# A change to a kernel

A Trainium2 kernel in raw Bass. Each change is traced through the code before it is run; then its result is given, and at the end why.

## The inputs

From the reference program:

~~~python
D_MODEL = 1024
BATCH = 1
SEQ = 256
DEPTH = 1
CHUNK = 64
GLA_HEADS = 4
GLA_DK = 64
GLA_DV = 128
GLA_GATE_RANK = 16
GLA_TAU = 16.0
ATT_HEADS = 8
ATT_DH = 64
IDX_HEADS = 8
IDX_DH = 32
TOPK_MAX = 256
Q_BLOCK = CHUNK
REL_BUCKETS = 32
REL_MAX_DIST = 128
N_GROUPS = 4
EXPERTS_PER_GROUP = 8
N_EXPERTS = N_GROUPS * EXPERTS_PER_GROUP
EXPERT_TOPK = 2
D_EXPERT = 128
EPS = 1e-6
GLA_QK_W = GLA_HEADS * GLA_DK
GLA_V_W = GLA_HEADS * GLA_DV
ATT_W = ATT_HEADS * ATT_DH
IDX_Q_W = IDX_HEADS * IDX_DH
SPLITS = (GLA_QK_W, GLA_QK_W, GLA_V_W, GLA_V_W, GLA_GATE_RANK, ATT_W, ATT_W, ATT_W, IDX_Q_W, IDX_DH, IDX_HEADS, D_MODEL, D_MODEL)
D_IN = 2 * GLA_QK_W + 2 * GLA_V_W + GLA_GATE_RANK + 3 * ATT_W + IDX_Q_W + IDX_DH + IDX_HEADS + 2 * D_MODEL
HEAD_DIM = 64
N_HEADS_FOX = 8
N_HEADS_DIL = 8
D_FOX = N_HEADS_FOX * HEAD_DIM
D_DIL = N_HEADS_DIL * HEAD_DIM
D_MIX = D_FOX + D_DIL
D_PROJ = 3 * D_FOX + 3 * D_DIL + N_HEADS_FOX
BLOCK = 128
ROPE_THETA = 10000.0
NEG = -1e30
def setup_inputs(seed=0):
    out = dict(first_inputs(seed))
    for name, value in second_inputs(seed + 1).items():
        if name != "x":
            out[name + "_2"] = value
    return out
def setup_inputs(seed=0):
    import zlib
    import numpy as np
    out = dict(_drawn_inputs(seed))
    spreads = {}
    factors = {'g_gla': 3.052,
     'g_q': 8.0,
     'g_k': 4.145,
     'b_re': 8.0,
     'q_norm_fox_2': 4.034,
     'q_norm_dil_2': 3.678,
     'k_norm_dil_2': 3.412,
     'out_norm_fox_2': 10.774,
     'out_norm_dil_2': 11.099,
     'b_router_group_2': 15.439,
     'b_router_expert_2': 27.009,
     'norm_ffn_2': 5.396}
    for name, (base, spread) in spreads.items():
        noise = np.random.default_rng([zlib.crc32(name.encode()), seed]).standard_normal(out[name].shape)
        drawn = base * np.exp(spread * noise) if base else spread * noise
        out[name] = jnp.asarray(drawn.astype(out[name].dtype))
    for name, factor in factors.items():
        out[name] = (out[name] * factor).astype(out[name].dtype)
    return out
~~~

## The kernel

This version passes the check below. Parts that the changes do not touch are left out, as marked.

~~~python
from contextlib import ExitStack
import numpy as np
import concourse.bass as bass
from concourse import mybir
F32 = mybir.dt.float32
I32 = mybir.dt.int32
ALU = mybir.AluOpType
ACT = mybir.ActivationFunctionType
AX = mybir.AxisListType
P = 128
T, D = 256, 1024
TT = T // P
# ... lines 13 to 20 left out
NE, NG, EPG = 32, 4, 8
NR_COLS = NG + NE
F1, F2 = 128, 512
EPS = 1e-6
NEG = -1e30
PICKED = -3e38
NEVER = 3e38
SLOTS = 32
NOWHERE = 4 * T
EG = 4
NGRP = NE // EG
RING = 6
SLOT = 4096
QA, KA, VA, RA, AL, QB, KB, VB, QI, KI, WI, GA, GB = (
    0, 256, 512, 1024, 1536, 1552, 2064, 2576, 3088, 3344, 3376, 3384, 4408)
R_MIX, R_FFN, R_MIX2, R_FFN2, R_OFOX, R_ODIL, R_GLA, R_GQ, R_GK, R_FQ, R_FK = (
    0, 8, 16, 24, 32, 36, 40, 41, 42, 43, 44)
NROWS = 45
C_ID, C_AFTER, C_BEFORE, C_ONES, C_UPTO, C_IOTA, C_CHUNK, C_COS, C_SIN, C_TOK, C_FOLD, C_ADM = (
# ... lines 40 to 45 left out
def shape_constants():
    c = np.zeros((P, NCONST1), np.float32)
    i, j = np.arange(P)[:, None], np.arange(P)[None, :]
    c[:, C_ID:C_ID + P] = i == j
    c[:, C_AFTER:C_AFTER + P] = (i > j) & (i // CHUNK == j // CHUNK)
# ... lines 51 to 57 stand in the diff
    inv = (1.0 / np.power(np.float32(10000.0), np.arange(0, DH, 2, dtype=np.float32) / np.float32(DH))).astype(np.float32)
    t, s = np.arange(T)[:, None], np.arange(T)[None, :]
    ang = np.arange(T, dtype=np.float32)[:, None] * inv[None, :]
# ... lines 61 to 82 left out
def program(nc, a, out):
    with ExitStack() as ctx:
# ... lines 85 to 90 left out
        x_sb = xx[:, 0:TT * D].rearrange("p (t d) -> p t d", t=TT)
        xnT = xx[:, TT * D:SLOT].rearrange("p (k t) -> p k t", k=KD)
# ... lines 93 to 96 left out
        b_route = sb("b_route", [P, 2, NR_COLS])
# ... lines 98 to 101 left out
        posm = sb("posm", [P, TT, NE + 2 * EG])
# ... lines 103 to 169 left out
        junk = [kb3(12, TT, D), xs]
        lg = [kb(at, TT * NR_COLS).rearrange("p (t n) -> p t n", t=TT) for at in (20, 16)]
        sel = [kb(at, TT * NE).rearrange("p (t n) -> p t n", t=TT) for at in (21, 16.5)]
        route_g = [kb(at, TT * 2 * 16).rearrange("p (t i n) -> p t i n", t=TT, i=2) for at in (22, 16.75)]
        route_e = [kb(at, TT * 2 * 40).rearrange("p (t i n) -> p t i n", t=TT, i=2) for at in (23, 17)]
        route_m = [kb(at, TT * 2 * 8).rearrange("p (t i n) -> p t i n", t=TT, i=2) for at in (24, 17.75)]
        route_t = [kb(at, TT * NG).rearrange("p (t n) -> p t n", t=TT) for at in (25, 17.875)]
        rows = kb(72, P)
        ps = ctx.enter_context(nc.psum_tensor("ps", [P, 8 * 512], F32))
        def bank(b, n=512, o=0):
            return ps[:, b * 512 + o:b * 512 + o + n]
# ... lines 181 to 198 left out
        s_dve = sem("dve_step")
# ... lines 200 to 208 left out
        s_sq = sem("norm_sums")
        s_ms = sem("means")
        s_rt = sem("roots")
        s_xs = sem("norm_scaled")
        s_rs = sem("norm_factors")
        s_ntp = sem("norm_transposed")
# ... lines 215 to 258 left out
        s_fo = sem("forget_product_out")
# ... lines 260 to 268 left out
        s_xn = sem("residual_added")
# ... lines 270 to 277 left out
        s_rl = sem("router_logits")
        s_rexp_in = sem("router_exp_in")
        s_rexp = sem("router_exp")
        s_sel = sem("routed")
        s_cnt = sem("expert_counts")
        s_pos = sem("route_positions")
# ... lines 284 to 309 left out
        ident = const[:, C_ID:C_ID + P]
        ones = const[:, C_ONES:C_ONES + P]
# ... lines 312 to 325 left out
        S_BLK2 = S_MOE1 - 7
        CH2_WO = 6
        ORDER_IN2 = (3, 4, 0, 1, 2, 5)
        S_MOE2 = S_BLK2 + 8
        FIRST1 = [S_MOE1, S_MOE1 + 1, S_MOE1 + 2, -3, -1, -2]
        FIRST2 = [S_MOE2, S_MOE2 + 1, -5, S_MOE2 + 2, S_MOE2 + 3, -2, S_MOE2 + 4, -1, S_MOE2 + 5, S_MOE2 + 6, -3, -4]
        AHEAD1 = {2: [S_MOE1 + 3 + n for n in range(3)], 3: [-5, S_MOE1 + 6, S_MOE1 + 7], 4: [-3, -1, -2],
                  5: [S_MOE1 + 8 + n for n in range(3)]}
        LOOP1, LOOP2 = S_MOE1 - 7, S_MOE2 - 5
        TURNS1, TURNS2 = 3 * NGRP // RING, 3 * NE // RING
        ORDER2 = [(j, kind) for j in range(EG) for kind in "gud"]
# ... lines 337 to 346 left out
        def _(sp):
            sp.dma_start(const[:, C_ID:C_ID + P], a["shape_const"][:, C_ID:C_ID + P]).then_inc(s_id, 16)
            for tt in range(TT):
                sp.dma_start(x_sb[:, tt, :], a["x"][0][tt * P:(tt + 1) * P, :]).then_inc((s_x, s_x1)[tt], 16)
# ... lines 351 to 391 left out
            first = [sp.alloc_register(f"sp_first{b}") for b in (0, 1)]
# ... lines 393 to 415 left out
            q1 = sp.snap(sp.snap(done) * TURNS1)
# ... lines 417 to 422 left out
            def load_moe2(n, g, s, q):
                j, kind = ORDER2[n]
                e = g * EG + j if isinstance(g, int) else sp.snap(g * EG + j)
                w = a[{"g": "w_gate_2", "u": "w_up_2", "d": "w_down_2"}[kind]][0][bass.ds(e, 1)]
                dst = slot3(s, F2 // P, D) if kind == "d" else slot3(s, KD, F2)
                w = w.rearrange("o (p k) f -> (o p) k f", p=P)
                if isinstance(g, int) and n == 9:
                    load(s, q, whole(dst[:, KD // 2:], w[:, KD // 2:]))
                else:
                    load(s, q, whole(dst, w))
            for n in (2, 0, 1, 3, 4):
                load_moe2(n, 0, FIRST2[n], q1)
            sp.wait_ge(s_fsc, 8)
            load_moe2(5, 0, FIRST2[5], q1)
            sp.wait_ge(s_flg, 16)
            sp.wait_ge(s_dlg, 16)
            load_moe2(7, 0, FIRST2[7], q1)
            sp.wait_ge(s_dpv, 8)
            load_moe2(10, 0, FIRST2[10], q1)
            w_half = a["w_gate_2"][0][EG - 1].rearrange("(p k) f -> p k f", p=P)[:, 0:KD // 2]
            sp.dma_start(half_w, w_half).then_inc(s_half, 16)
            for n in (6, 8):
                load_moe2(n, 0, FIRST2[n], q1)
            sp.wait_ge(s_pos, 2)
            sp.wait_ge(s_xs, 6)
            for n in (11, 9):
                load_moe2(n, 0, FIRST2[n], q1)
            sp.reg_mov(rounds[1], 1)
            sp.reg_mov(first[1], 1)
            with sp.Fori(0, rounds[1]) as r:
                with sp.Fori(first[1], NGRP) as g:
                    q = sp.snap(q1 + r * TURNS2 + g * 2)
                    for n in range(12):
                        load_moe2(n, g, LOOP2 + n, q)
# ... lines 457 to 461 left out
            sp.dma_start(out[:, 0:512].rearrange("(t p) d -> p t d", p=P), x_sb[:, :, 0:512]).then_inc(s_out, 16)
# ... lines 463 to 470 stand in the diff
        x_rstd = stat[:, 174:176]
        m8 = stat[:, 112:120]
        m16 = stat[:, 112:128].rearrange("p (t n) -> p t n", t=TT)
# ... lines 474 to 525 left out
        N_SMALL = 16 * len(SMALL)
        NTP0 = (0, 4, 12, 16)
# ... lines 528 to 533 stand in the diff
            elif m % 2 == 1:
                eng.wait_ge(s_xn, 2 * (m - 1) + 2 * tt + 2)
# ... lines 536 to 539 left out
        def _(pool):
# ... lines 541 to 550 left out
            for tt in range(TT):
                nk = P * (tt + 1)
                pool.wait_ge(s_mask, tt + 1)
                pool.tensor_tensor(bm[tt], bm[tt], pick_mask[:, tt:tt + 1, 0:nk].broadcast_to([P, AH, nk]),
                                   ALU.add).then_inc(s_bm, 1)
# ... lines 556 to 609 left out
        def _(act):
            act.dma_start(gcol[:, 0:KD], a["g_mix"][0].rearrange("(p k) -> p k", p=P)).then_inc(s_gain, 16)
            def root(n):
                act.wait_ge(s_ms, n)
                act.activation(st_r, st_a, ACT.Sqrt).then_inc(s_rt, 1)
            def warm_root(i):
                act.activation(warm[:, 1 + i:2 + i], warm[:, 0:1], ACT.Sqrt)
            def out_sums(i, tt, normalised):
                act.wait_ge(s_on, normalised)
                act.activation(junk_o[i][:, tt, :], o_tm[i][:, tt, :], ACT.Square,
                               accum_out=st_a[:, 2 * i + tt:2 * i + tt + 1]).then_inc(s_osq, 1)
# ... lines 621 to 625 left out
            def both_attentions():
                for i in range(8 + 1):
                    if i < 8:
                        tt, m = PAIRS[i]
                        nk = NKV[tt]
                        for e in range(2):
# ... lines 632 to 634 left out
                            act.activation(p, p, ACT.Exp, scale=-1.0, bias=negmax[:, c:c + 1],
                                           accum_out=rsum[:, c:c + 1]).then_inc(s_fex, 1)
# ... lines 637 to 643 left out
                    if i < 8:
                        for e in range(2):
# ... lines 646 to 648 left out
                            act.activation(p, p, ACT.Exp, scale=-1.0, bias=d_negmax[:, c:c + 1],
                                           accum_out=d_rsum[:, c:c + 1]).then_inc(s_dex, 1)
# ... lines 651 to 653 left out
            def norm(m, row):
# ... lines 655 to 659 left out
                def squares():
                    for tt in range(TT):
                        x_ready(act, m, tt)
                        act.activation((junk[0] if m == 0 else junk2)[:, tt, :], x_sb[:, tt, :], ACT.Square,
                                       accum_out=st_a[:, tt:tt + 1]).then_inc(s_sq, 1)
# ... lines 665 to 668 left out
                for k in (4, 5, 6, 7) if m == 0 else (0, 1, 4, 5):
                    act.wait_ge(s_ntp, NTP0[m] + k // 2 + 1)
                    act.activation((x_T if m == 0 else xnT)[:, k, :], bank(norm_bank(m) + k // 2, T, (k % 2) * T), ACT.Copy,
                                   scale=gcol[:, row + k:row + k + 1]).then_inc(s_nev_a, 1)
                if m > 0:
                    squares()
                    root(ROOTS[f"x{m}"])
# ... lines 676 to 690 stand in the diff
                if m == 1:
                    for tt in range(TT):
                        act.wait_ge(s_xs, 3 + tt)
                        act.dma_start(xs_dram[tt * P:(tt + 1) * P, :], xs[:, tt, :]).then_inc(s_xd, 16)
            def sparse_attention():
                for i in range(8 + 1):
                    if i < 8:
                        tt, m = PAIRS[i]
                        nk = NKV[tt]
                        for e in range(2):
# ... lines 701 to 703 left out
                            act.activation(p, p, ACT.Exp, scale=-1.0, bias=negmax[:, c:c + 1],
                                           accum_out=rsum[:, c:c + 1]).then_inc(s_ex, 1)
                    if i >= 1:
# ... lines 707 to 710 left out
                        act.activation(two(probT, nw), two(bank(2 * (i % 2)), nw), ACT.Copy).then_inc(s_pT, 1)
            def moe(b):
# ... lines 713 to 726 left out
                def group2(n):
                    for j in range(EG):
                        u1 = act.snap(n * EG + (j + 1))
                        gate(u1, j)
                        if j == 0:
                            act.wait_ge(s_ptp[1], act.snap(n + 1))
                            act.wait_ge(s_scat, act.snap(n * EG + 2))
                            act.activation(pick_T2[:, 0:2 * T], bank(4), ACT.Copy).then_inc(s_pkT[1], 1)
# ... lines 735 to 795 left out
            for n in range(3):
# ... lines 797 to 799 left out
                if n == 0:
                    act.wait_ge(s_go, 1)
                    for i in range(2):
                        act.activation(og.rearrange("p t (n i e) -> p t n i e", n=2, i=2)[:, :, :, i],
                                       bank(6 + i).rearrange("p (t n e) -> p t n e", t=TT, n=2),
                                       ACT.Copy).then_inc(s_gog, 1)
                    root(ROOTS["gla"])
                if n == 1:
                    act.wait_ge(s_gtp, 1)
                    act.activation(gla_T, tiles4(4), ACT.Copy, scale=gcol[:, R_GLA:R_GLA + 1]).then_inc(s_gT, 1)
            act.wait_ge(s_mask, 2)
            act.wait_ge(s_htp, 1)
            act.activation(qT, tiles4(4), ACT.Copy, scale=gcol[:, R_GQ:R_GQ + 1]).then_inc(s_hT_a, 1)
            sparse_attention()
            act.wait_ge(s_otp, 1)
            act.activation(att_T, tiles4(4), ACT.Copy).then_inc(s_oT, 1)
# ... lines 816 to 819 left out
            act.activation(lg[0], lg[0], ACT.Exp).then_inc(s_rexp, 1)
            moe(0)
# ... lines 822 to 828 stand in the diff
                if n == 0:
                    act.wait_ge(s_fz, 2)
# ... lines 831 to 835 left out
                if n == 1:
                    act.wait_ge(s_fc, 1)
                    act.wait_ge(s_clr, 64)
                    for p0, e in ((96, 0), (32, 1)):
                        act.activation(aug_l2[p0:p0 + AH, e],
                                       bank(4, T)[p0:p0 + AH].unsqueeze(1).broadcast_to([AH, AH // 2, T]),
                                       ACT.Copy).then_inc(s_aug, 1)
# ... lines 843 to 870 left out
        def _(dve):
            done = [0]
            def step(ins):
                done[0] += 1
                ins.then_inc(s_dve, 1)
                dve.wait_ge(s_dve, done[0])
            def note(ins):
                done[0] += 1
                ins.then_inc(s_dve, 1)
            def rstd(name, n, width):
                dve.tensor_scalar(st_a, st_a, 4.0 / width, 4 * EPS, ALU.mult, ALU.add).then_inc(s_ms, 1)
                dve.wait_ge(s_rt, ROOTS[name])
                dve.wait_ge(s_ms, ROOTS[name])
                step(dve.reciprocal(st_y, st_r))
                step(dve.tensor_tensor(st_z, st_a, st_y, ALU.mult))
                step(dve.scalar_tensor_tensor(out=st_z, in0=st_z, scalar=-1.0, in1=st_y, op0=ALU.mult, op1=ALU.mult))
                step(dve.scalar_tensor_tensor(out=st_y, in0=st_z, scalar=3.0, in1=st_y, op0=ALU.add, op1=ALU.mult))
            def norm(m, row):
                if m == 0:
# ... lines 890 to 894 left out
                    dve.wait_ge(s_sq, 2)
# ... lines 896 to 900 left out
                    dve.tensor_copy(x_rstd, st_y[:, 0:TT]).then_inc(s_diag, 1)
# ... lines 902 to 904 left out
                    for k in (0, 4):
                        dve.tensor_tensor(xnT[:, k:k + 4, :], x_T[:, k:k + 4, :],
                                          bank(5, T).unsqueeze(1).broadcast_to([P, 4, T]), ALU.mult).then_inc(s_xs, 1)
# ... lines 908 to 911 left out
                for k in (2, 3, 6, 7):
                    dve.wait_ge(s_ntp, NTP0[m] + k // 2 + 1)
                    dve.tensor_scalar(xnT[:, k, :], bank(norm_bank(m) + k // 2, T, (k % 2) * T), gcol[:, row + k:row + k + 1], None,
                                      ALU.mult).then_inc(s_nev_d, 1)
                if m > 0:
# ... lines 917 to 935 stand in the diff
                rstd(name, g, n)
                xv = x.rearrange("p (g n) -> p g n", n=n)
                return dve.tensor_tensor(xv, xv, st_y[:, 0:g].unsqueeze(2).broadcast_to([P, g, n]), ALU.mult)
            def sparse_attention(beside):
                for i in range(8):
# ... lines 941 to 945 left out
                    for e in range(2):
                        c = 8 * tt + 2 * m + e
                        dve.tensor_tensor_reduce(out=prob[i % 2][:, e * T:e * T + nk], in0=bank(4 + e, nk),
                                                 in1=bm[tt][:, 2 * m + e, :], scale=-1.0, scalar=NEVER, op0=ALU.add,
                                                 op1=ALU.min, accum_out=negmax[:, c:c + 1]).then_inc(s_lg, 1)
# ... lines 951 to 979 left out
            def both_attentions():
                for i in range(8):
# ... lines 982 to 986 left out
                    for e in range(2):
                        c = 8 * tt + 2 * m + e
                        dve.tensor_tensor_reduce(out=f_prob[i % 2][:, e * T:e * T + nk], in0=bank(4, nk, e * T),
                                                 in1=const2[:, C2_CAUSAL + tt * T:C2_CAUSAL + tt * T + nk], scale=-1.0,
                                                 scalar=NEVER, op0=ALU.add, op1=ALU.min,
                                                 accum_out=negmax[:, c:c + 1]).then_inc(s_flg, 1)
# ... lines 993 to 997 left out
                    for e in range(2):
                        c = 8 * tt + 2 * m + e
                        dve.tensor_tensor_reduce(out=d_prob[i % 2][:, e * T:e * T + nk], in0=bank(5 + e, nk),
                                                 in1=const2[:, C2_DILMASK + tt * T:C2_DILMASK + tt * T + nk],
                                                 scale=-1.0, scalar=NEVER, op0=ALU.add, op1=ALU.min,
                                                 accum_out=d_negmax[:, c:c + 1]).then_inc(s_dlg, 1)
# ... lines 1004 to 1011 left out
            def pick_slots(b, c0, i=0):
                shape = [P, TT, EG, SLOTS]
                iota = const[:, C_IOTA:C_IOTA + SLOTS].unsqueeze(1).unsqueeze(1).broadcast_to(shape)
                dve.tensor_tensor((pick2 if b == 1 else picks[i]).rearrange("p t (j s) -> p t j s", j=EG),
                                  posm[:, :, group_columns(c0)].unsqueeze(3).broadcast_to(shape), iota,
                                  ALU.is_equal).then_inc(s_pick[b], 1)
# ... lines 1018 to 1034 left out
            def clear_route(b):
# ... lines 1036 to 1038 left out
                    dve.sem_inc(s_ysb_d[b], 1)
                note(dve.memset(route_g[b][:, :, :, :], NEG))
# ... lines 1041 to 1085 stand in the diff
                step(dve.tensor_reduce(st_a[:, TT:2 * TT], comb[:, :, 0:NE], AX.X, ALU.add))
                step(dve.tensor_tensor(st_a[:, 0:TT], st_a[:, 0:TT], st_a[:, TT:2 * TT], ALU.mult))
                step(dve.reciprocal(st_a[:, 0:TT], st_a[:, 0:TT]))
                step(dve.tensor_tensor(comb[:, :, 0:NE], comb[:, :, 0:NE],
                                       st_a[:, 0:TT].unsqueeze(2).broadcast_to([P, TT, NE]), ALU.mult))
                step(dve.tensor_copy(comb[:, :, NE:], comb[:, :, 0:EG]))
# ... lines 1092 to 1097 stand in the diff
                dve.tensor_copy(nround[0:1, b:b + 1], st_a[0:1, 5:6]).then_inc(s_rounds, 1)
                if b == 0:
                    pick_slots(0, EG, 1)
            def moe(b):
# ... lines 1102 to 1107 left out
                def gathered(n):
                    for half in range(2):
                        dve.wait_ge(s_xgp[b], n * 2 + half + 1 if isinstance(n, int) else dve.snap(n * 2 + (half + 1)))
# ... lines 1111 to 1132 left out
                def group2(n, r, c_next):
                    gathered(n)
                    for j in range(EG):
                        u1 = dve.snap(n * EG + (j + 1))
                        hidden(u1, j)
                        dve.wait_ge(s_h[1], u1)
                        dve.transpose(hid[1][:, j, :].rearrange("p (c s) -> p c s", c=4),
                                      hid_tm[1][:, j % 2].rearrange("p (u c) -> p c u", c=4)).then_inc(s_hid[1], 1)
                        if j == 0:
                            dve.wait_ge(s_ptp[1], dve.snap(n + 1))
                            dve.wait_ge(s_scat, dve.snap(n * EG + 2))
                            dve.tensor_copy(pick_T2[:, 2 * T:4 * T], bank(5)).then_inc(s_pkT_d, 1)
                            next_picks(n, r, c_next)
                        dve.wait_ge(s_y[1], u1)
                        dve.wait_ge(s_scat, u1)
                        dve.tensor_copy(y_exp[:, j % 2], bank(4 + j % 2, T)).then_inc(s_ysb_d[1], 1)
# ... lines 1149 to 1288 left out
            for n in range(4):
# ... lines 1290 to 1295 left out
                dve.tensor_tensor(mixT[:, 2 * n:2 * n + 2, :], mixT[:, 2 * n:2 * n + 2, :], gb,
                                  ALU.add).then_inc(s_mix, 1)
            clear_route(0)
            for n, (half, tt) in enumerate(OUT_ORDER):
                xv = x_sb[:, tt, half * 512:half * 512 + 512]
                dve.wait_ge(s_wo, n + 1)
# ... lines 1302 to 1309 stand in the diff
            dve.wait_ge(s_f, 2)
            for tt in range(TT):
                dve.scalar_tensor_tensor(out=f_z[:, tt * AH:(tt + 1) * AH], in0=bank(5, AH, tt * AH),
                                         scalar=x_rstd[:, tt:tt + 1], in1=b_fa[:, :], op0=ALU.mult,
                                         op1=ALU.add).then_inc(s_fz, 1)
            for n, dst in enumerate((q2_tm, k2_tm, q_tm, k_tm, v_tm)):
# ... lines 1316 to 1322 left out
                if n == 1:
# ... lines 1324 to 1331 left out
                    group_norm("dil", arena[:, 20 * 256:28 * 256], kb(12, 2048), 32, DH).then_inc(s_dn, 1)
# ... lines 1333 to 1347 left out
            def add_product(n, i, tt, half, done):
                xv = x_sb[:, tt, half * 512:half * 512 + 512]
                dve.wait_ge(s_wo, 4 + n)
                dve.scalar_tensor_tensor(out=xv, in0=bank(BRANCH_BANK[(i, tt)][half]),
                                         scalar=st_y[:, 2 * i + tt:2 * i + tt + 1], in1=xv, op0=ALU.mult,
                                         op1=ALU.add).then_inc(done, 1)
# ... lines 1354 to 1360 left out
            dve.wait_ge(s_fo, 2)
            add_product(3, DIL, 0, 0, s_xn)
            add_product(4, DIL, 0, 1, s_xn)
            dve.wait_ge(s_osq, 4)
            rstd("out1", 4, AW)
# ... lines 1366 to 1378 stand in the diff
        def _(pe):
            read = [0]
            def mm(dst, w, x, start, stop):
                ins = pe.matmul(dst, w, x, start=start, stop=stop, skip_group_check=True)
                if read[0]:
                    ins.then_inc(s_used, read[0])
                    read[0] = 0
                    return None
                return ins
# ... lines 1388 to 1396 left out
            def transposes(m_count, src, b0, sem_done, every):
                for m in range(m_count):
                    for tt in range(TT):
                        ins = pe.transpose(bank(b0 + m // 2, P, (m % 2) * T + tt * P), src(m, tt), ident)
                        if read[0]:
                            ins.then_inc(s_used, read[0])
# ... lines 1403 to 1405 left out
            def norm(m):
                if m == 0:
                    pe.wait_ge(s_id, 16)
                    for tt in range(TT):
                        x_ready(pe, 0, tt)
                        for k in range(KD):
                            ins = pe.transpose(bank(norm_bank(0) + k // 2, P, (k % 2) * T + tt * P),
                                               x_sb[:, tt, :].rearrange("p (i k) -> p k i", k=KD)[:, k, :], ident)
                            if tt == 1 and k % 2 == 1:
                                ins.then_inc(s_ntp, 1)
                    return
                for tt in range(TT):
                    x_ready(pe, m, tt)
                    for k in range(KD):
                        ins = pe.transpose(bank(norm_bank(m) + k // 2, P, (k % 2) * T + tt * P),
                                           x_sb[:, tt, :].rearrange("p (i k) -> p k i", k=KD)[:, k, :], ident)
                        if tt == 1 and k % 2 == 1:
                            ins.then_inc(s_ntp, 1)
# ... lines 1424 to 1430 stand in the diff
                        read[0] = 0
                    if k % 2 == 1:
                        ins.then_inc(s_ntp, 1)
            def normed_tile(m, tt, k):
                pe.wait_ge((s_nev_a, s_nev_d)[k // 2 % 2], NEV0[m] + 4 * tt + 2 * (k // 4) + k % 2 + 1)
            def router(b, tt):
                for k in range(KD):
                    normed_tile(2 * b + 1, tt, k)
                    if k == 0:
# ... lines 1440 to 1447 stand in the diff
                for tt in range(TT):
# ... lines 1449 to 1569 left out
            def out_product(w0, q, src):
                for n, (half, tt) in enumerate(OUT_ORDER):
                    if n < 2:
                        arrived(w0 + half, q)
                    w = slot3(w0 + half, KD, 512)
# ... lines 1575 to 1608 stand in the diff
                done = pe.alloc_register(f"pe_done{b}")
                pe.reg_mov(rounds, 1)
                pe.reg_mov(done, 0)
# ... lines 1612 to 1714 left out
                def group2(n, c, q):
# ... lines 1716 to 1722 left out
                    for j in range(EG):
# ... lines 1724 to 1738 left out
                        if j == 0:
                            pe.wait_ge(s_pick[1], val(n * 2 + 2))
                            pe.wait_ge(s_rounds, 2)
                            for e in range(EG):
                                for tt in range(TT):
                                    ins = pe.transpose(bank(4 + e // 2, P, (e % 2) * T + tt * P),
                                                       pick_w4[:, tt, e * P:(e + 1) * P], ident)
                                    if read[0]:
                                        ins.then_inc(s_used, read[0])
# ... lines 1748 to 1756 left out
                        for f in range(F2 // P):
                            for part in range(4):
                                ins = mm(bank(4 + j % 2, T)[32 * part:32 * part + 32],
                                         hid[1][:, j, f * SLOTS:(f + 1) * SLOTS], w[:, f, part * T:(part + 1) * T], f == 0,
                                         f == F2 // P - 1)
                        ins.then_inc(s_y[1], 1)
                        read[0] += c[3 * j + 2] >= 0
                s0 = (LOOP1, LOOP2)[b]
                first = pe.alloc_register(f"pe_first{b}")
                pe.reg_mov(first, 3 if b == 0 else 1)
                if b == 0:
                    gather(0)
                    group(0, FIRST1[0:3], 0, 0)
                    group(1, FIRST1[3:6], 0, 1)
                    for n in range(2, 6):
                        group(n, AHEAD1[n], 0, n % 2, n // 4)
                    pe.wait_ge(s_xg[0], 2 * 6 + 2)
                else:
                    group2(0, FIRST2, q_base)
                release()
                with pe.Fori(0, rounds) as r:
                    with pe.Fori(first, NGRP // 2 if b == 0 else NGRP) as g:
                        if b == 0:
                            q = pe.snap(r * TURNS1 + g)
# ... lines 1781 to 1975 left out
            q1 = moe(0, 0)
# ... lines 1977 to 2042 left out
            branch_transposes(DIL, 1)
# ... lines 2044 to 2058 stand in the diff
         "w_out", "g_ffn", "w_rg", "b_rg", "w_re", "b_re", "w_gate", "w_up", "w_down", "norm_mix_2", "w_in_2",
         "b_forget_2", "q_norm_fox_2", "k_norm_fox_2", "q_norm_dil_2", "k_norm_dil_2", "out_norm_fox_2",
# ... lines 2061 to 2074 left out
~~~

## The check

Each version is built for the chip and then run in the instruction-level simulator with its race detector on. The run must end, and the outputs must be finite and agree with the reference within bounds. A version can fail by a data race, a semaphore race, a deadlock, NaN or inf, wrong values, a read of memory that it has not written, or a refusal by the build. The simulator fills memory that was never written with NaN and refuses most reads of bytes that still belong to an earlier tile.

## Change 1, to the kernel above

~~~diff
--- before.py
+++ after.py
@@ -51,7 +51,7 @@
     c[:, C_BEFORE:C_BEFORE + P] = i < j
     c[:, C_ONES:C_ONES + P] = 1.0
     c[:, C_UPTO:C_UPTO + P] = i <= j
-    c[:, C_IOTA:C_IOTA + SLOTS] = np.arange(SLOTS)
+    c[:, C_IOTA:C_IOTA + SLOTS] = 1 + np.arange(SLOTS)
     c[:, C_FOLD:C_FOLD + AH] = i % 32 == np.arange(AH)[None, :]
     c[:, C_CHUNK:C_CHUNK + 2] = i // CHUNK == np.arange(2)[None, :]
     c[:, C_TOK:C_TOK + TT] = i + P * np.arange(TT)[None, :] - NOWHERE
@@ -463,8 +463,9 @@
             sp.wait_ge(s_fin_d, 4)
             sp.dma_start(out_quarter(3), x_quarter(3)).then_inc(s_out, 16)
             sp.wait_ge(s_out, 48)
-        ROOTS = {"x0": 1, "dsa": 2, "gla": 3, "x1": 4, "x2": 5, "dil": 6, "fox": 7, "out0": 8, "out1": 9,
-                 "x3": 10}
+        ROOTS = {"x0": 1, "dsa": 2, "gla": 3, ("x1", 0): 4, ("x1", 1): 5, "x2": 6, "dil": 7, "fox": 8, "out0": 9,
+                 "out1": 10, ("x3", 0): 11, ("x3", 1): 12}
+        FACTORS = {("x1", 0): 1, ("x1", 1): 2, "x2": 3, ("x3", 0): 4, ("x3", 1): 5}
         st_a, st_r, st_y, st_z = stat[:, 0:32], stat[:, 32:64], stat[:, 64:96], stat[:, 224:256]
         w_idx = stat[:, 96:112]
         warm = stat[:, 168:174]
@@ -528,6 +529,12 @@
         NEV0 = (0, 4, 12, 16)
         def norm_bank(m):
             return 4
+        def tile_place(m, tt, k):
+            if (m, tt) == (3, 0):
+                return bank((0, 2)[k // 2 % 2], P, (2 * (k // 4) + k % 2) * P)
+            return bank(norm_bank(m) + k // 2, P, (k % 2) * T + tt * P)
+        def tile_stat(v, tt):
+            return v[:, 16 + tt:17 + tt]
         def x_ready(eng, m, tt):
             if m == 0:
                 eng.wait_ge((s_x, s_x1)[tt], 16)
@@ -676,15 +683,16 @@
             def norm_by_tile(m, row):
                 for tt in range(TT):
                     x_ready(act, m, tt)
-                    act.activation(junk[m // 2][:, tt, :], x_sb[:, tt, :], ACT.Square, accum_out=st_a[:, tt:tt + 1]).then_inc(s_sq, 1)
+                    act.activation(junk[m // 2][:, tt, :], x_sb[:, tt, :], ACT.Square,
+                                   accum_out=tile_stat(st_a, tt)).then_inc(s_sq, 1)
                     for k in (0, 1, 4, 5):
                         act.wait_ge(s_ntp, NTP0[m] + 4 * tt + k // 2 + 1)
-                        act.activation(xnT[:, k, tt * P:(tt + 1) * P],
-                                       bank(norm_bank(m) + k // 2, P, (k % 2) * T + tt * P), ACT.Copy,
+                        act.activation(xnT[:, k, tt * P:(tt + 1) * P], tile_place(m, tt, k), ACT.Copy,
                                        scale=gcol[:, row + k:row + k + 1]).then_inc(s_nev_a, 1)
-                root(ROOTS[f"x{m}"])
-                act.wait_ge(s_rs, m)
+                    act.wait_ge(s_ms, ROOTS[f"x{m}", tt])
+                    act.activation(tile_stat(st_r, tt), tile_stat(st_a, tt), ACT.Sqrt).then_inc(s_rt, 1)
                 for tt in range(TT):
+                    act.wait_ge(s_rs, FACTORS[f"x{m}", tt])
                     act.activation(xs[:, tt, :].rearrange("p (k i) -> p i k", k=KD),
                                    x_sb[:, tt, :].rearrange("p (i k) -> p i k", k=KD), ACT.Copy,
                                    scale=x_rstd[:, tt:tt + 1]).then_inc(s_xs, 1)
@@ -822,7 +830,7 @@
             norm(2, R_MIX2)
             act.wait_ge(s_f, 1)
             act.activation(f_parts, bank(2, T), ACT.Copy).then_inc(s_fpe, 1)
-            act.wait_ge(s_rs, 2)
+            act.wait_ge(s_rs, FACTORS["x2"])
             for n, dst in enumerate((q2_tm, k2_tm, q_tm, k_tm, v_tm)):
                 act.wait_ge(s_proj, CH_BG + n + 1)
                 act.activation(dst[:, 0, :], bank(2 * (n % 2)), ACT.Copy, scale=x_rstd[:, 0:1]).then_inc(s_pev_a, 1)
@@ -917,19 +925,25 @@
                     dve.wait_ge(s_sq, 2 * m + 2)
                     rstd(f"x{m}", TT, D)
                     dve.tensor_copy(x_rstd, st_y[:, 0:TT]).then_inc(s_rs, 1)
-                    dve.wait_ge(s_rs, m)
+                    dve.wait_ge(s_rs, FACTORS[f"x{m}"])
             def norm_tile(m, row, tt):
                 dve.wait_ge(s_xn, 2 * (m - 1) + 2 * tt + 2)
                 for k in (2, 3, 6, 7):
                     dve.wait_ge(s_ntp, NTP0[m] + 4 * tt + k // 2 + 1)
-                    dve.tensor_scalar(xnT[:, k, tt * P:(tt + 1) * P],
-                                      bank(norm_bank(m) + k // 2, P, (k % 2) * T + tt * P),
+                    dve.tensor_scalar(xnT[:, k, tt * P:(tt + 1) * P], tile_place(m, tt, k),
                                       gcol[:, row + k:row + k + 1], None, ALU.mult).then_inc(s_nev_d, 1)
-            def norm_factors(m):
-                dve.wait_ge(s_sq, 2 * m + 2)
-                rstd(f"x{m}", TT, D)
-                dve.tensor_copy(x_rstd, st_y[:, 0:TT]).then_inc(s_rs, 1)
-                dve.wait_ge(s_rs, m)
+            def norm_factors(m, tt):
+                a, r, y, z = [tile_stat(v, tt) for v in (st_a, st_r, st_y, st_z)]
+                dve.wait_ge(s_sq, 2 * m + tt + 1)
+                dve.tensor_scalar(a, a, 4.0 / D, 4 * EPS, ALU.mult, ALU.add).then_inc(s_ms, 1)
+                dve.wait_ge(s_rt, ROOTS[f"x{m}", tt])
+                dve.wait_ge(s_ms, ROOTS[f"x{m}", tt])
+                step(dve.reciprocal(y, r))
+                step(dve.tensor_tensor(z, a, y, ALU.mult))
+                step(dve.scalar_tensor_tensor(out=z, in0=z, scalar=-1.0, in1=y, op0=ALU.mult, op1=ALU.mult))
+                dve.scalar_tensor_tensor(out=x_rstd[:, tt:tt + 1], in0=z, scalar=3.0, in1=y, op0=ALU.add,
+                                         op1=ALU.mult).then_inc(s_rs, 1)
+                dve.wait_ge(s_rs, FACTORS[f"x{m}", tt])
             def group_norm(name, x, sq, g, n):
                 step(dve.tensor_tensor(sq, x, x, ALU.mult))
                 step(dve.tensor_reduce(st_a[:, 0:g], sq.rearrange("p (g n) -> p g n", n=n), AX.X, ALU.add))
@@ -1041,45 +1055,41 @@
                 note(dve.memset(route_e[b][:, :, :, :], NEVER))
                 step(dve.memset(route_m[b][:, :, :, :], NEVER))
                 step(dve.memset(route_g[b][:, :, 0, 8:15], NEVER))
+            def route_tile(b, tt):
+                gl, gr, el, er = [v[:, tt, i, :] for v in (route_g[b], route_e[b]) for i in range(2)]
+                mg, me = route_m[b][:, tt, 0, :], route_m[b][:, tt, 1, :]
+                m_tile, g_off = m16[:, tt, :], route_t[b][:, tt, 0:NG]
+                dve.wait_ge(s_rl, 2 * b + tt + 1)
+                step(dve.scalar_tensor_tensor(out=lg[b][:, tt, :], in0=bank(4, NR_COLS, tt * NR_COLS),
+                                              scalar=x_rstd[:, tt:tt + 1], in1=b_route[:, b, :], op0=ALU.mult,
+                                              op1=ALU.add))
+                step(dve.tensor_copy(gl[:, 0:NG], lg[b][:, tt, 0:NG]))
+                step(dve.max(m_tile, gl[:, 0:8]))
+                step(dve.tensor_copy(mg[:, 0:1], m_tile[:, 0:1]))
+                step(dve.match_replace(gr, mg, gl, PICKED))
+                step(dve.tensor_scalar(g_off, gr[:, 0:NG], PICKED, NEG, ALU.not_equal, ALU.mult))
+                step(dve.tensor_tensor(el[:, 0:NE].rearrange("p (g e) -> p g e", g=NG),
+                                       lg[b][:, tt, NG:].rearrange("p (g e) -> p g e", g=NG),
+                                       g_off.unsqueeze(2).broadcast_to([P, NG, EPG]), ALU.add))
+                step(dve.max(m_tile, el[:, 0:NE]))
+                step(dve.tensor_copy(me[:, 0:2], m_tile[:, 0:2]))
+                step(dve.match_replace(er, me, el, PICKED))
+                dve.tensor_scalar(sel[b][:, tt, :], er[:, 0:NE], PICKED, None, ALU.is_equal).then_inc(s_sel, 1)
             def route(b):
-                gl, gr, el, er = route_g[b][:, :, 0, :], route_g[b][:, :, 1, :], route_e[b][:, :, 0, :], route_e[b][:, :, 1, :]
+                el = route_e[b][:, :, 0, :]
                 mg, me = route_m[b][:, :, 0, :], route_m[b][:, :, 1, :]
-                dve.wait_ge(s_rl, b + 1)
-                for tt in range(TT):
-                    step(dve.scalar_tensor_tensor(out=lg[b][:, tt, :], in0=bank(4, NR_COLS, tt * NR_COLS),
-                                                  scalar=x_rstd[:, tt:tt + 1], in1=b_route[:, b, :], op0=ALU.mult,
-                                                  op1=ALU.add))
-                step(dve.tensor_copy(gl[:, :, 0:NG], lg[b][:, :, 0:NG]))
-                note(dve.max(m16[:, 0, :], gl[:, 0, 0:8]))
-                step(dve.max(m16[:, 1, :], gl[:, 1, 0:8]))
-                step(dve.tensor_copy(mg[:, :, 0:1], m16[:, :, 0:1]))
-                note(dve.match_replace(gr[:, 0, :], mg[:, 0, :], gl[:, 0, :], PICKED))
-                step(dve.match_replace(gr[:, 1, :], mg[:, 1, :], gl[:, 1, :], PICKED))
-                g_off = route_t[b][:, :, 0:NG]
-                step(dve.tensor_scalar(g_off, gr[:, :, 0:NG], PICKED, -NEG, ALU.is_equal, ALU.mult))
-                step(dve.tensor_scalar(g_off, g_off, NEG, None, ALU.add))
-                step(dve.tensor_tensor(el[:, :, 0:NE].rearrange("p t (g e) -> p t g e", g=NG),
-                                       lg[b][:, :, NG:].rearrange("p t (g e) -> p t g e", g=NG),
-                                       g_off.unsqueeze(3).broadcast_to([P, TT, NG, EPG]), ALU.add))
-                note(dve.max(m16[:, 0, :], el[:, 0, 0:NE]))
-                step(dve.max(m16[:, 1, :], el[:, 1, 0:NE]))
-                step(dve.tensor_copy(me[:, :, 0:2], m16[:, :, 0:2]))
-                note(dve.match_replace(er[:, 0, :], me[:, 0, :], el[:, 0, :], PICKED))
-                step(dve.match_replace(er[:, 1, :], me[:, 1, :], el[:, 1, :], PICKED))
-                dve.tensor_scalar(sel[b], er[:, :, 0:NE], PICKED, None, ALU.is_equal).then_inc(s_sel, 1)
                 step(dve.tensor_tensor(lg[b][:, :, 0:NG], lg[b][:, :, 0:NG], mg[:, :, 0:1].broadcast_to([P, TT, NG]),
                                        ALU.subtract))
                 dve.tensor_tensor(lg[b][:, :, NG:], el[:, :, 0:NE], me[:, :, 0:1].broadcast_to([P, TT, NE]),
                                   ALU.subtract).then_inc(s_rexp_in, 1)
-                dve.wait_ge(s_sel, b + 1)
+                dve.wait_ge(s_sel, 2 * b + 2)
                 dve.wait_ge(s_pos, b + 1)
                 step(dve.scalar_tensor_tensor(out=posm[:, :, 0:NE],
                                               in0=bank(5, TT * NE).rearrange("p (t n) -> p t n", t=TT), scalar=1.0,
                                               in1=sel[b], op0=ALU.add, op1=ALU.mult))
-                step(dve.tensor_scalar(posm[:, :, 0:NE], posm[:, :, 0:NE], -1.0, None, ALU.add))
+                pick_slots(b, 0)
                 step(dve.tensor_scalar(posm[:, :, NE:], posm[:, :, 0:2 * EG], -float(SLOTS), None, ALU.add))
                 dve.sem_inc(s_posm[b], 1)
-                pick_slots(b, 0)
                 dve.wait_ge(s_rexp, b + 1)
                 step(dve.tensor_reduce(st_a[:, 0:TT], lg[b][:, :, 0:NG], AX.X, ALU.add))
                 step(dve.tensor_tensor(comb[:, :, 0:NE], lg[b][:, :, NG:], sel[b], ALU.mult))
@@ -1092,6 +1102,7 @@
                 dve.wait_ge(s_cnt, b + 1)
                 weigh_slots(b, 0, 1)
                 step(dve.tensor_reduce(st_a[0:1, 4:5], bank(4, NE)[0:1], AX.X, ALU.max))
+                step(dve.tensor_scalar(st_a[0:1, 4:5], st_a[0:1, 4:5], float(SLOTS), None, ALU.add))
                 step(dve.tensor_scalar(st_a[0:1, 8:16], const[0:1, C_IOTA:C_IOTA + T // SLOTS], float(SLOTS),
                                        st_a[0:1, 4:5], ALU.mult, ALU.is_lt))
                 step(dve.tensor_reduce(st_a[0:1, 5:6], st_a[0:1, 8:16], AX.X, ALU.add))
@@ -1302,8 +1313,11 @@
                 dve.tensor_tensor(xv, bank(2 * tt + half), xv, ALU.add).then_inc(s_xn, 1)
                 if n == 2:
                     norm_tile(1, R_FFN, 0)
+                    norm_factors(1, 0)
+                    route_tile(0, 0)
             norm_tile(1, R_FFN, 1)
-            norm_factors(1)
+            norm_factors(1, 1)
+            route_tile(0, 1)
             route(0)
             moe(0)
             norm(2, R_MIX2)
@@ -1366,13 +1380,16 @@
             dve.sem_inc(s_orf, 1)
             clear_route(1)
             add_product(5, FOX, 1, 0, s_fo)
+            norm_tile(3, R_FFN2, 0)
+            norm_factors(3, 0)
             add_product(6, FOX, 1, 1, s_fo)
             dve.wait_ge(s_fo, 4)
             add_product(7, DIL, 1, 0, s_xn)
-            norm_tile(3, R_FFN2, 0)
+            route_tile(1, 0)
             add_product(8, DIL, 1, 1, s_xn)
             norm_tile(3, R_FFN2, 1)
-            norm_factors(3)
+            norm_factors(3, 1)
+            route_tile(1, 1)
             route(1)
             moe(1)
         @block.tensor
@@ -1424,7 +1441,7 @@
             def norm_tile(m, tt):
                 x_ready(pe, m, tt)
                 for k in range(KD):
-                    ins = pe.transpose(bank(norm_bank(m) + k // 2, P, (k % 2) * T + tt * P),
+                    ins = pe.transpose(tile_place(m, tt, k),
                                        x_sb[:, tt, :].rearrange("p (i k) -> p k i", k=KD)[:, k, :], ident)
                     if read[0]:
                         ins.then_inc(s_used, read[0])
@@ -1440,8 +1457,13 @@
                         normed_tile(2 * b + 1, tt, 1)
                     ins = mm(bank(4, NR_COLS, tt * NR_COLS), xnT[:, k, tt * P:(tt + 1) * P], w_route[b][:, k, :],
                              k == 0, k == KD - 1)
-                if tt == 1:
-                    ins.then_inc(s_rl, 1)
+                ins.then_inc(s_rl, 1)
+            def open_accumulator(b, half, tt):
+                pe.wait_ge(s_xn, 4 * b + 2 * tt + half + 1)
+                mm(bank(2 * tt + half), ident, x_sb[:, tt, half * 512:half * 512 + 512], True, False)
+            def open_quarters(tt, parts):
+                for part in parts:
+                    mm(bank(part, T, tt * T), ident, x_sb[:, tt, part * T:(part + 1) * T], True, False)
             def normed(m, k):
                 pe.wait_ge((s_nev_a, s_nev_d)[k // 2 % 2], NEV0[m] + 2 * (k // 4) + k % 2 + 1)
             def tm_chunk(w, b0, between=None):
@@ -1575,34 +1597,34 @@
                     for k in range(KD):
                         if n == 0 and k % 2 == 0:
                             pe.wait_ge(s_mix, 4 + k // 2 + 1)
+                        if (n, k) == (3, 2):
+                            router(0, 0)
                         ins = mm(bank(2 * tt + half), src[:, k, tt * P:(tt + 1) * P], w[:, k, :], k == 0,
                                  k == KD - 1)
                     ins.then_inc(s_wo, 1)
                     read[0] += n >= 2
                     if n == 2:
                         norm_tile(1, 0)
-                router(0, 0)
+                open_accumulator(0, 0, 0)
                 norm_tile(1, 1)
             def moe(b, q_base):
-                def open_accumulator(half, tt):
-                    pe.wait_ge(s_xn, 4 * b + 2 * tt + half + 1)
-                    mm(bank(2 * tt + half), ident, x_sb[:, tt, half * 512:half * 512 + 512], True, False)
                 router(b, 1)
                 if b == 0:
-                    open_accumulator(0, 0)
-                    open_accumulator(1, 0)
-                    open_accumulator(0, 1)
-                    open_accumulator(1, 1)
+                    open_accumulator(0, 1, 0)
+                    open_accumulator(0, 0, 1)
+                    open_accumulator(0, 1, 1)
                 else:
-                    for part in range(4):
-                        mm(bank(part), ident, x_sb[:, :, part * T:(part + 1) * T], True, False)
-                pe.wait_ge(s_sel, b + 1)
+                    open_quarters(0, (1, 3))
+                    open_quarters(1, range(4))
                 before = const[:, C_BEFORE:C_BEFORE + P]
                 pe.wait_ge(s_nev_a, NEV0[2 * b + 1] + 8)
                 pe.wait_ge(s_nev_d, NEV0[2 * b + 1] + 8)
-                mm(bank(5, 2 * NE), before, sel[b][:, :, :], True, False)
-                mm(bank(5, NE, NE), ones, sel[b][:, 0, :], False, True).then_inc(s_pos, 1)
+                pe.wait_ge(s_sel, 2 * b + 1)
+                mm(bank(5, NE, NE), ones, sel[b][:, 0, :], True, False)
+                mm(bank(5, NE), before, sel[b][:, 0, :], True, True)
                 mm(bank(4, NE), ones, sel[b][:, 0, :], True, False)
+                pe.wait_ge(s_sel, 2 * b + 2)
+                mm(bank(5, NE, NE), before, sel[b][:, 1, :], False, True).then_inc(s_pos, 1)
                 mm(bank(4, NE), ones, sel[b][:, 1, :], False, True).then_inc(s_cnt, 1)
                 pe.wait_ge(s_xs, 2 * b + 4)
                 rounds = pe.alloc_register(f"pe_rounds{b}")
@@ -2044,15 +2066,15 @@
             branch_product(DIL, 0, 1, w_dil)
             pe.wait_ge(s_fo, 2)
             branch_product(FOX, 1, 0, w_fox)
+            norm_tile(3, 0)
             branch_product(FOX, 1, 1, w_fox)
             read[0] += 1
             branch_product(DIL, 1, 0, w_dil)
-            pe.wait_ge(s_fo, 4)
-            norm_tile(3, 0)
+            router(1, 0)
             branch_product(DIL, 1, 1, w_dil)
-            router(1, 0)
+            read[0] += 1
+            open_quarters(0, (0, 2))
             norm_tile(3, 1)
-            read[0] += 1
             moe(1, q1)
 CONSTS = ("shape_const", "shape_const2", "shape_onehot", "shape_heads")
 NAMES = ("x", "g_mix", "w_in", "w_alpha2", "b_alpha", "g_gla", "w_br_gla", "g_q", "g_k", "rel_bias", "w_br_att",
~~~

### Trace

1. The hunks, in order.
   - `C_IOTA` becomes 1..32.
   - `ROOTS` gains per-tile entries, and `FACTORS` numbers `s_rs`.
   - `tile_place` sends (m=3, tt=0) to banks 0 and 2. `tile_stat` uses stat columns 16 and 17.
   - ACT `norm_by_tile` takes roots per tile. The wait for x2 on `s_rs` becomes 3.
   - DVE: `norm_factors(m, tt)`, new `route_tile`, shorter `route`, unshifted `posm`, and +32 in the round count.
   - The DVE main line calls these earlier in both blocks.
   - PE: `s_rl` once per tile, `open_accumulator` and `open_quarters` moved or new, `router(0, 0)` inside out_product, `sel` products split by tile, and block 2's tail reordered without `pe.wait_ge(s_fo, 4)`.

2. Is the shifted iota consistent? `posm` is (pos+1)*sel, so a picked token holds 1, 2, ... and an unpicked one 0. Slots are 1..32, so pos 0 matches slot 1 and 0 matches nothing. The second copy subtracts 32, so pos 32 becomes 1. For rounds, iota gives 32..256 compared with max+32. A maximum of 40 gives 32<72 and 64<72 true and 96<72 false, so 2 rounds. The printed uses agree.

3. Do the counts hold? `s_ms` and `s_rt` follow gla 3, (x1,0) 4, (x1,1) 5, x2 6, dil 7, fox 8, out0 9, out1 10, (x3,0) 11, (x3,1) 12. `s_sq` is 2 after m=0. `norm_factors(1,0)` waits 3, (1,1) waits 4, x2 waits 6, and m=3 waits 7 and 8. `s_rs` is 1, 2, 3, 4, 5. Each value has its producer.

4. Does `g_off` keep its meaning? `PICKED, NEG, ALU.not_equal, ALU.mult` gives a zero for the picked group and -1e30 for the others, as the two removed instructions did. Every dependent DVE instruction is under `step`, which waits on completion.

5. Could block 1 deadlock? At n=2 DVE waits in `route_tile(0,0)` for `s_rl` 1 before it adds n=3. PE runs `router(0,0)` at n=3, k=2. That needs tile 0's evacuations, which ACT and DVE issue earlier. ACT's root needs `s_ms` 4, sent by `norm_factors(1,0)`. PE then finishes n=3 and DVE adds, making `s_xn` 4. No cycle is printed. In `norm_tile(1,0)` the first transpose consumes `read[0]`, so no `ins` in the router is None.

6. Can tile 1's transposes in bank 4 meet DVE's read of tile 0's logits? `x_ready(pe,1,1)` waits `s_xn` 4, and that add follows the stepped read in `route_tile(0,0)`. Ordered.

7. Does `st_y` survive for the remaining branch products? They read columns 0..3, while `norm_factors(3,0)` writes columns 16 and 17 and `x_rstd`. Disjoint. For `st_a`, `s_orf` is raised once rstd "out1" is complete; ACT's matching wait is in omitted lines.

8. The split products in `moe`. PE waits `s_sel` 2b+1, meaning only tile 0 is routed. It then issues `mm(bank(4, NE), ones, sel[b][:, 0, :], True, False)`, writing bank 4 columns 0..31. DVE's `route_tile(b, 1)` reads `bank(4, NR_COLS, tt * NR_COLS)`, columns 36..71 of the same bank, after `s_rl` 2b+2. What keeps the write behind that read? The old wait on `s_sel` did, because the single increment followed both tiles' reads. Now `s_sel` 2b+2 is waited only after this matmul. `s_nev_a` and `s_nev_d` precede the logit read. `s_xn` 4 also precedes `route_tile(0,1)`. Nothing printed orders them. The PSUM page of the Trainium skill says a TensorE write and a VectorE read in one bank and quadrant collide even at disjoint columns; the hardware neither arbitrates nor stalls. All 128 partitions are involved, so all quadrants are shared.

9. Is bank-level ordering a real concern of this kernel? In `router`, k=0 is preceded by `normed_tile(2 * b + 1, tt, 1)`. In block 1 that makes PE await the k=1 evacuation, whose columns start at 256 for tile 0, away from the router's 72. That wait is needed for the bank, not for bytes.

10. `norm_tile(3, 0)` with `tile_place`. k=0, 1, 4, 5 go to bank 0 at 0, 128, 256, 384; k=2, 3, 6, 7 go to bank 2. `s_ntp` rises after k=1 to 17, and ACT may then read bank 0. PE goes on through k=2 and k=3 and writes k=4 into bank 0 with no wait; the loop holds only `x_ready` at the top. ACT's copies of k=0 and k=1 are therefore unordered with PE's k=4 and k=5. DVE has the same exposure in bank 2 for k=2, 3 against 6, 7. In the old layout each k pair had its own bank. This is a second unordered pair and is likely to overlap in time.

11. Do the start flags survive? In bank 5, columns 32..63 are opened with True, then columns 0..31 with True. The PSUM page says first_mm clears the written bits of the whole bank in the quadrants it writes. The later `mm(bank(5, NE, NE), before, ..., False, True)` then finds clear bits and overwrites, losing tile 0's counts for tile 1's positions. `open_quarters` likewise opens bank 0 at 0 for tt=0 and at 256 for tt=1, both True. Later accumulation would replace tile 0's residual. These are wrong finite values, visible only when outputs are compared.

12. The removed `pe.wait_ge(s_fo, 4)`: `norm_tile(3,1)` waits `s_xn` 8, which follows DVE's own `s_fo` wait, so banks 4..7 are covered there. For `router(1,0)` in bank 4, `BRANCH_BANK` is among the omitted lines, so that stays open.

13. Weighing. Step 11 gives wrong values on every schedule, but at the final comparison. Steps 8 and 10 are missing orderings on a shared bank, present whatever the timing, and the race detector would report them during the run, first at bank 4 in block 1. The version is expected to stop on a PSUM bank conflict, with wrong values as the next most likely result.

Verdict before the run: it fails with a data race (chance of passing: 10 in 100).

### Result

The version failed with a data race.

~~~text
PsumBankConflict: PSUM bank conflict (core 0): DVE READ(ps) and the earlier PE WRITE(ps) both use PSUM bank 4, partitions 0-31, and nothing orders them: the earlier instruction is PE instruction #573 and engine DVE is only synchronized with PE instructions through #567.
Prior Instruction I-2705 :  PE Matmult out=[dt.float32@ps_set+2048:[[4096, 128], [1, 32]]] in=[dt.float32@arena_set+5376:[[23040, 128], [1, 32]], dt.float32@const_set+384:[[812, 128], [1, 128]]] start_tensor_calc=True stop_tensor_calc=False tile_size=(128, 128) tile_position=(0, 0) 
Current Instruction I-1349 : DVE TensorScalarPtr wait:S[router_logits]>=2 out=[dt.float32@arena_set+5156:[[23040, 128], [1, 36]]] in=[dt.float32@ps_set+2084:[[4096, 128], [1, 36]], dt.float32@stat_set+175:[[256, 128], [1, 1]], dt.float32@b_route_set:[[72, 128], [1, 36]]] op0=AluOpType.mult reverse0=False op1=AluOpType.add reverse1=False apply_transpose=False is_tensor_scalar_addr=False is_scalar_tensor_tensor=True is_tensor_tensor_scan=False negate_second_output=False  update:S[dve_step]++1
~~~

## Trying a fix

Step 8 found it: instruction #573 is the bank 4 count product, DVE's `S[router_logits]>=2` read is tile 1's, and its synchronization stops at #567. That product belongs behind `s_sel` 2b+2. Steps 10 and 11 need later `s_ntp` waits and single bank openings; step 12, `s_fo` 4.

~~~diff
--- before.py
+++ after.py
@@ -534,4 +534,6 @@
                 return bank((0, 2)[k // 2 % 2], P, (2 * (k // 4) + k % 2) * P)
             return bank(norm_bank(m) + k // 2, P, (k % 2) * T + tt * P)
+        def tile_written(m, tt, k):
+            return NTP0[m] + 4 * tt + (k // 2 | (2 if (m, tt) == (3, 0) else 0)) + 1
         def tile_stat(v, tt):
             return v[:, 16 + tt:17 + tt]
@@ -687,5 +689,5 @@
                                    accum_out=tile_stat(st_a, tt)).then_inc(s_sq, 1)
                     for k in (0, 1, 4, 5):
-                        act.wait_ge(s_ntp, NTP0[m] + 4 * tt + k // 2 + 1)
+                        act.wait_ge(s_ntp, tile_written(m, tt, k))
                         act.activation(xnT[:, k, tt * P:(tt + 1) * P], tile_place(m, tt, k), ACT.Copy,
                                        scale=gcol[:, row + k:row + k + 1]).then_inc(s_nev_a, 1)
@@ -930,5 +932,5 @@
                 dve.wait_ge(s_xn, 2 * (m - 1) + 2 * tt + 2)
                 for k in (2, 3, 6, 7):
-                    dve.wait_ge(s_ntp, NTP0[m] + 4 * tt + k // 2 + 1)
+                    dve.wait_ge(s_ntp, tile_written(m, tt, k))
                     dve.tensor_scalar(xnT[:, k, tt * P:(tt + 1) * P], tile_place(m, tt, k),
                                       gcol[:, row + k:row + k + 1], None, ALU.mult).then_inc(s_nev_d, 1)
@@ -1464,5 +1466,5 @@
             def open_quarters(tt, parts):
                 for part in parts:
-                    mm(bank(part, T, tt * T), ident, x_sb[:, tt, part * T:(part + 1) * T], True, False)
+                    mm(bank(part, T, tt * T), ident, x_sb[:, tt, part * T:(part + 1) * T], tt == 0, False)
             def normed(m, k):
                 pe.wait_ge((s_nev_a, s_nev_d)[k // 2 % 2], NEV0[m] + 2 * (k // 4) + k % 2 + 1)
@@ -1622,7 +1624,7 @@
                 pe.wait_ge(s_sel, 2 * b + 1)
                 mm(bank(5, NE, NE), ones, sel[b][:, 0, :], True, False)
-                mm(bank(5, NE), before, sel[b][:, 0, :], True, True)
+                mm(bank(5, NE), before, sel[b][:, 0, :], False, True)
+                pe.wait_ge(s_sel, 2 * b + 2)
                 mm(bank(4, NE), ones, sel[b][:, 0, :], True, False)
-                pe.wait_ge(s_sel, 2 * b + 2)
                 mm(bank(5, NE, NE), before, sel[b][:, 1, :], False, True).then_inc(s_pos, 1)
                 mm(bank(4, NE), ones, sel[b][:, 1, :], False, True).then_inc(s_cnt, 1)
@@ -2071,4 +2073,5 @@
             read[0] += 1
             branch_product(DIL, 1, 0, w_dil)
+            pe.wait_ge(s_fo, 4)
             router(1, 0)
             branch_product(DIL, 1, 1, w_dil)
~~~

The bank 4 count now follows both logit reads. In block 2, ACT waits for `s_ntp` 19 and DVE for 20, each bank's last transpose, and the two shared banks keep their bits after one opening. The `s_fo` 4 wait follows `branch_product(FOX, 1, 1, w_fox)`, so it closes no cycle. The remaining risk is the left-out `BRANCH_BANK` and arena lifetimes; a pass is likelier than not. Chance of passing: 69 in 100.

The patched version passed the check.

The pass confirms that the patched version meets the check; it was not run on a chip. The count product's move cures the reported race, giving up that product's overlap with tile 1's routing. The later `s_ntp` waits and openings were not tested alone. The `s_fo` 4 wait guesses at the left-out `BRANCH_BANK` and may be surplus. The single openings apply to more than "the two shared banks": `open_quarters` opens four, banks 0 to 3, and the count products open bank 5.

## Why change 1 failed

The PSUM page of the Trainium skill gives the rule: two engines may not use one bank and quadrant at the same time, even at different columns. Before the change a single `s_sel` increment followed both tiles' logit reads, and every counting product waited on it. On a chip such an overlap raises `PSUM_COLLISION` and the reader mostly gets wrong data; whether it occurs depends on timing (not run).

The trace in hindsight. Step 8 decided it. Step 4 overstates `step`: the `sel` write in `route_tile` raises `s_sel` instead, and `route` waits for that before it uses `sel`. Step 7 errs in one detail: `norm_factors(3, 0)` writes column 16 only, and column 17 belongs to `norm_factors(3, 1)`. Step 12 left `BRANCH_BANK` open, and the result does not settle it. The failing run stopped before step 10's pair in banks 0 and 2 and before block 2's openings in step 11. The patched version mends them, but no run shows either fault alone. That the residual would be lost rests partly on left-out accumulating products (not run).

To carry over. When one semaphore increment covering two tiles is split per tile, check each instruction that the old wait held back, by PSUM bank and quadrant, against the other engines' accesses for the second tile, reads and writes alike, even where the columns differ.
